# A change to a kernel

A Trainium2 kernel in raw Bass. Each change is traced through the code before it is run; then its result is given, and at the end why.

## The inputs

From the reference program:

~~~python
D_MODEL = 2048
BATCH = 1
SEQ = 512
DEPTH = 1
D_INNER = D_MODEL
GLA_WIDTH = D_INNER // 2
GLA_HEADS = 4
GLA_HEAD_V = GLA_WIDTH // GLA_HEADS
GLA_HEAD_K = GLA_HEAD_V // 2
GLA_KEY_WIDTH = GLA_HEADS * GLA_HEAD_K
GLA_LOWRANK = 16
GLA_TAU = 16.0
HGRN_WIDTH = D_INNER - GLA_WIDTH
HGRN_EXPAND = 128
HGRN_HEADS = HGRN_WIDTH // HGRN_EXPAND
HGRN_HEAD_V = HGRN_WIDTH // HGRN_HEADS
CHUNK = 64
EPS = 1e-6
SPLIT_SIZES = (GLA_KEY_WIDTH, GLA_KEY_WIDTH, GLA_WIDTH, GLA_WIDTH, GLA_LOWRANK,
               HGRN_WIDTH, HGRN_WIDTH, HGRN_WIDTH, HGRN_WIDTH)
D_PROJ = sum(SPLIT_SIZES)
kernel_name = "hymba_gla_hgrn2_parallel_layer"
_drawn_inputs = setup_inputs
def setup_inputs(seed: int = 0) -> dict:
    key = jax.random.key(seed)
    ks = jax.random.split(key, 12)
    f32 = jnp.float32
    x = jax.random.normal(ks[0], (BATCH, SEQ, D_MODEL), f32)
    norm_w = 1.0 + 0.02 * jax.random.normal(ks[1], (DEPTH, D_MODEL), f32)
    w_in = jax.random.normal(ks[2], (DEPTH, D_MODEL, D_PROJ), f32) * D_MODEL ** -0.5
    gla_w_up = jax.random.normal(ks[3], (DEPTH, GLA_LOWRANK, GLA_KEY_WIDTH), f32) * GLA_LOWRANK ** -0.5
    gla_b_up = 0.1 * jax.random.normal(ks[4], (DEPTH, GLA_KEY_WIDTH), f32)
    gla_norm_w = 1.0 + 0.02 * jax.random.normal(ks[5], (DEPTH, GLA_WIDTH), f32)
    hgrn_lb_logits = 0.5 * jax.random.normal(ks[6], (DEPTH + 1, HGRN_WIDTH), f32)
    hgrn_norm_w = 1.0 + 0.02 * jax.random.normal(ks[7], (DEPTH, HGRN_WIDTH), f32)
    w_out = jax.random.normal(ks[8], (DEPTH, D_INNER, D_MODEL), f32) * D_INNER ** -0.5
    final_norm_w = 1.0 + 0.02 * jax.random.normal(ks[9], (D_MODEL,), f32)
    return {"x": x, "norm_w": norm_w, "w_in": w_in, "gla_w_up": gla_w_up,
            "gla_b_up": gla_b_up, "gla_norm_w": gla_norm_w,
            "hgrn_lb_logits": hgrn_lb_logits, "hgrn_norm_w": hgrn_norm_w,
            "w_out": w_out, "final_norm_w": final_norm_w}
def setup_inputs(seed=0):
    import zlib
    import numpy as np
    out = dict(_drawn_inputs(seed))
    spreads = {}
    factors = {'gla_b_up': 3.589, 'gla_norm_w': 7.445, 'hgrn_norm_w': 7.912, 'final_norm_w': 2.786}
    for name, (base, spread) in spreads.items():
        noise = np.random.default_rng([zlib.crc32(name.encode()), seed]).standard_normal(out[name].shape)
        drawn = base * np.exp(spread * noise) if base else spread * noise
        out[name] = __import__('jax').numpy.asarray(drawn.astype(out[name].dtype))
    for name, factor in factors.items():
        out[name] = (out[name] * factor).astype(out[name].dtype)
    return out
~~~

## The kernel

This version passes the check below. Parts that the changes do not touch are left out, as marked.

~~~python
from contextlib import ExitStack
import concourse.bass as bass
from concourse import mybir
ALU = mybir.AluOpType
ACT = mybir.ActivationFunctionType
F32 = mybir.dt.float32
F32R = mybir.dt.float32r
U8 = mybir.dt.uint8
P = 128
T = 512
D = 2048
NT = T // P
KT = D // P
GLA_H, HG_H = 4, 8
LOWRANK = 16
TAU = 16.0
EPS = 1e-6
SCALE = float(P) ** -0.5
GW = 512
PK = 2
NP = KT // PK
RAW, SPL = 2, 4
LEAD = 3
C_GQ, C_GK, C_GV, C_GG = 0, 512, 1024, 2048
C_LR = 3072
C_HQ, C_HF, C_HI, C_HG = 3088, 4112, 5136, 6160
G_V, G_A, G_C, G_D, G_E, G_F, G_END = 0, 2, 4, 8, 10, 14, 18
HP = NP // 2
LNEXP = "natural_log_exp_and_others"
# ... lines 30 to 35 stand in the diff
KEYS = [P, P - 4, P - 4, P - 16, P // 2 + 2, P // 2 + 2]
LATER = [(0, 3 * QUAD), (P * 3 // 4, 2 * QUAD), (P * 5 // 4, QUAD)]
QW = P * 3 // 2
KL = [0, 1, 1, 0, 1, 0]
T_HQ, T_HF, T_GA = 8, 16, 20
LN_SHIFT = 2
F_N = G_F * NP
HT = T // 2
OPERANDS = [("S1", 0), ("A11", 0), ("S3", 0), ("S2", 0), ("A11", 1), ("S3", 1), ("A12", 0), ("A22", 0), ("S4", 0),
            ("A12", 1), ("S1", 1), ("S2", 1), ("A22", 1), ("S4", 1)]
SUMS = [("S3", 0), ("S1", 0), ("S2", 0), ("S3", 1), ("S4", 0), ("S1", 1), ("S2", 1), ("S4", 1)]
PRODUCTS = [("Z", "A11"), ("W", "A12"), ("X", "A11"), ("Y", "S1"), ("X", "S2"), ("W", "A22"), ("Y", "S4"), ("X", "S3"),
            ("Z", "S2"), ("Y", "S1"), ("Z", "S3"), ("W", "A22"), ("Y", "S4"), ("X", "A12")]
ADDS_ON = (4, 6, 7, 8, 10, 12)
TAKEN_FIRST = {4: 2, 5: 1, 6: 3, 7: 4, 8: 0, 9: 6, 10: 8, 11: 5, 12: 9, 13: 7}
BLOCKS = {"B11": (0, 0), "B12": (0, 1), "B21": (1, 0), "B22": (1, 1)}
COPIED = [("X1", "B11"), ("X3", "B12"), ("X2", "B22"), ("X4", "B21")]
ADDED = [("X1", "B12"), ("X3", "B22"), ("X2", "X1"), ("X4", "X2")]
XS = [name for name, _ in COPIED]
WEIGHTS = [(1, "B11"), (0, "B21"), (0, "B11"), (0, "X1"), (0, "X2"), (0, "X4"), (0, "B22"), (0, "X3"),
# ... lines 56 to 60 left out
NPROD = len(PRODUCTS)
# ... lines 62 to 68 left out
    def __init__(self, eng, sem, i=0, per=0):
        self.eng, self.sem, self.i, self.per, self.n = eng, sem, i, per, 0
# ... lines 71 to 75 left out
def hymba_kernel(nc, x, norm_w, w_in, gla_w_up, gla_b_up, gla_norm_w, lb_logits, hgrn_norm_w, w_out,
                 final_norm_w, out):
    with ExitStack() as ctx:
# ... lines 79 to 84 left out
        def sem(name):
            return ctx.enter_context(nc.semaphore(name))
        h_hi = sb("h_hi", [P, KT, T], F32R)
        h_lo = sb("h_lo", [P, KT, T], F32R)
# ... lines 89 to 91 left out
        feat = sb("feat", [P, 24, T])
        val = sb("val", [P, NT, 1024])
        bcum = sb("bcum", [P, T])
        gdec = sb("gdec", [P, T])
        ex_all = sb("ex", [P, 4 * T])
        ex = [ex_all[:, i * T:(i + 1) * T] for i in range(4)]
        eq4 = ex_all[:, 2 * T:2 * T + NT * QW]
        kl = [sb(f"kl{i}", [P, T]) for i in range(2)]
        ql = [sb("ql0", [P, T]), sb("ql1", [P, T // 2])]
# ... lines 101 to 103 left out
        att = sb("att", [P, T])
        state = sb("state", [P, 3 * P])
        vst = [sb(f"vst{i}", [P, NT, P]) for i in range(2)]
        sq_lo = sb("sq_lo", [P, T], F32R)
        dec = sb("dec", [P, 2])
        lrw = sb("lrw", [P, KT, 2 * LOWRANK], F32R)
        reset = sb("reset", [P, T], U8)
        mask0 = sb("mask0", [P, P], U8)
        mask_q = sb("mask_q", [P, 3, P // (4 * QUAD)], U8)
        mask16 = sb("mask16", [P, T // 2], U8)
# ... lines 114 to 121 left out
        rsum = sb("rsum", [P, NT])
        rs = sb("rs", [P, 4 * NT])
        sums_at = place["feat"] + 16 * T * 4
# ... lines 125 to 131 left out
        sc = [ps("sc0"), ps("sc1")]
        po = ps("po")
        st = ps("st")
        side = [sc[0], sc[1], po, st]
        xin = feat[:, 0:16, :].rearrange("p (t a) n -> p t (a n)", t=NT)
# ... lines 137 to 151 left out
        banks = {"X": main[0:2], "Y": main[2:4], "Z": sc, "W": [po, st]}
        def wslot(q):
            return raw[:, q, :, :] if q < RAW else feat[:, 8 + 2 * (q - RAW):10 + 2 * (q - RAW), :]
        def operand(name, b):
            t = slice(4 * b, 4 * b + 4)
            g, h = slice(8 + 4 * b, 12 + 4 * b), slice(0, HT)
            late = slice(HT, T)
# ... lines 159 to 174 left out
        x_in = [sem(f"x_in{t}") for t in range(NT)]
# ... lines 176 to 180 left out
        x2_in = [sem(f"x2_in{t}") for t in range(NT)]
# ... lines 182 to 191 left out
        a_step, v_step, p_step = sem("a_step"), sem("v_step"), sem("p_step")
        lb_arg, z_ok, k_ok, y_fn, ysum, yrt = (sem(n) for n in ("lb_arg", "z_ok", "k_ok", "y_fn", "ysum", "yrt"))
        mid_ok, ln_ok, s_step, norm_ok = sem("mid_ok"), sem("ln_ok"), sem("s_step"), sem("norm_ok")
        sc_seen, qe_ok = sem("sc_seen"), sem("qe_ok")
        quad_ok = sem("quad_ok")
        xss = sem("xss")
        xn_ok = sem("xn_ok")
        xt_ps, xt_hi, xt_lo = sem("xt_ps"), sem("xt_hi"), sem("xt_lo")
        par_ps = sem("par_ps")
        lb_e = sem("lb_e")
        lrw_hi, lrw_ok, lr_ps, lr_ok = sem("lrw_hi"), sem("lrw_ok"), sem("lr_ps"), sem("lr_ok")
        lr_hi = sem("lr_hi")
        z_ps, z_abs = sem("z_ps"), sem("z_abs")
        hi_ok, lo_ok, piece_done = sem("hi_ok"), sem("lo_ok"), sem("piece_done")
        full = sem("full")
        free = [sem(f"free{c}") for c in range(4)]
        g_ok = sem("g_ok")
        gate_ok = sem("gate_ok")
        nb_ps, nb_ok, nb_ok_act, y_sq = sem("nb_ps"), sem("nb_ok"), sem("nb_ok_act"), sem("y_sq")
# ... lines 211 to 216 stand in the diff
        po_read, sq_sum = sem("po_read"), sem("sq_sum")
        yss, yn = sem("yss"), sem("yn")
        def op_count(name, b):
            return OPERANDS.index((name, b)) + 1
        def sum_count(name, b):
            return SUMS.index((name, b)) + 1
        def weight_piece(pair, name, q):
            if name in XS:
                return w_sum[pair, XS.index(name), q]
            kh, nh = BLOCKS[name]
            r0, c0 = (kh * KT // 2 + q * PK) * P, pair * D // 2 + nh * GW
            return w_out[r0:r0 + PK * P, c0:c0 + GW].rearrange("(k p) n -> p k n", p=P)
        def wait_bank(eng, G, c):
            if c < 3:
                eng.wait_ge(full, G * 3 + (c + 1))
            else:
                eng.wait_ge(piece_done, G * NP + NP)
        def queries(l):
            return ql[0 if l in (0, PACKED) else 1]
        def ms_bank(nx):
            return sc[0] if nx == 2 else po
        block = ctx.enter_context(nc.Block())
        @block.sync
        def _(sp):
# ... lines 241 to 273 left out
            for f in range(NF):
# ... lines 275 to 281 left out
                elif idx == 1:
# ... lines 283 to 300 left out
            sp.wait_ge(out_done, 2 * 16 * NT)
        @block.gpsimd
        def _(pool):
# ... lines 304 to 315 left out
            step(pool.memset(reset[:, :].rearrange("p (c n) -> p c n", c=NT)[:, :, 0:1], 0.0))
# ... lines 317 to 323 left out
            s, m = LV[3], gdec[:, 0:T // 2]
            step(pool.memset(m, 1.0))
            step(pool.affine_select(out=m, in_=m, compare_op=ALU.is_ge, fill=0.0, base=0,
                                    pattern=[[0, NT], [-2 * s, P // (2 * s)], [0, s]], channel_multiplier=1))
            step(pool.affine_select(out=m, in_=m, compare_op=ALU.is_ge, fill=0.0, base=s - 1,
                                    pattern=[[0, NT], [2 * s, P // (2 * s)], [0, s]], channel_multiplier=-1))
# ... lines 330 to 339 left out
            step(pool.memset(att[:, :], 0.0))
# ... lines 341 to 362 left out
        def _(pe):
            def products(p, c, tokens_stationary):
                s = p % SPL
                cs = slice(c * P, (c + 1) * P)
                for kk in range(PK):
# ... lines 368 to 374 left out
                    for j, (a, b) in enumerate(pairs):
                        mm = pe.matmul(main[c][:, :], a, b, start=(k == 0 and j == 0), stop=(k == KT - 1 and j == 2))
                if c == 3:
                    mm.then_inc(piece_done, 1)
                elif p == NP - 1:
                    mm.then_inc(full, 1)
# ... lines 381 to 386 left out
                        if p == 0:
                            pe.wait_ge(free[c], G * 1)
                        products(p, c, tokens_stationary)
                        for f in tasks.get(4 * p + c, ()):
                            f()
            def by_tile(G, pieces, before=lambda p, c: None, after=lambda p, c: None):
                for c in range(4):
                    for p in pieces:
                        if c == 0:
                            pe.wait_ge(lo_ok, G * NP + (p + 1))
                        before(p, c)
                        products(p, c, True)
                        after(p, c)
            def head_tasks(H, X, nx, at):
                def transposes():
                    pe.wait_ge(kd_ok, H + 1)
                    for c in range(3):
                        mm = pe.transpose(st[:, c * P:(c + 1) * P], kd[:, c * P:(c + 1) * P], ident[:, :])
                    mm.then_inc(kT_ps, 1)
                def level(l):
# ... lines 407 to 413 stand in the diff
                                               kl[1][:, c * P:c * P + KEYS[l]], eq4[:, c * QW:(c + 1) * QW],
                                               start=True, stop=True)
                            mm.then_inc(sc_ps, 1)
                            return
                        w = P if l == 0 else P // 2
                        m, at_key = KEYS[l], P // 2 if l == PACKED else P
                        for c in range(NT):
                            mm = pe.matmul(sc[l % 2][0:m, c * w:(c + 1) * w],
                                           kl[KL[l]][:, c * at_key:c * at_key + m],
                                           queries(l)[:, c * w:(c + 1) * w], start=True, stop=True)
                        mm.then_inc(sc_ps, 1)
                    return f
                def update(xx):
                    def f():
                        if xx == 0:
                            pe.wait_ge(kT_ok, H + 1)
                        pe.wait_ge(v_ok, X + (xx + 1))
                        for c in range(3):
                            mm = pe.matmul(st[:, c * P:(c + 1) * P], kdT[:, c * P:(c + 1) * P], vst[vs(xx)][:, c, :],
                                           start=True, stop=True)
                        mm.then_inc(u_ps, 1)
# ... lines 435 to 441 stand in the diff
                        elif xx:
                            pe.wait_ge(po_read, H + 1)
                        for c in range(NT):
                            cs = slice(c * P, (c + 1) * P)
                            mm = pe.matmul(po[:, cs], vst[vs(xx)][:, c, :], att[:, cs], start=True, stop=(c == 0))
                            if c:
                                before = slice((c - 1) * P, c * P)
                                mm = pe.matmul(po[:, cs], state[:, before], qe[at["slot"]][:, before],
                                               start=False, stop=True)
                        mm.then_inc(o_ps, 1)
                    return f
                def meansq():
                    pe.wait_ge(sq_cut, H + 1)
                    ms = ms_bank(nx)
                    pe.matmul(ms[:, :], ones_r[:, :], sq_hi, start=True, stop=False)
                    pe.matmul(ms[:, :], ones_r[:, :], sq_lo[:, :], start=False, stop=True).then_inc(ms_ps, 1)
                def vs(xx):
                    return xx if nx == 2 else at["slot"]
                todo = {}
                todo.setdefault(at["T"], []).append(transposes)
                for l in range(NL):
                    todo.setdefault(at["L"][l], []).append(level(l))
                for xx in range(nx):
                    todo.setdefault(at["U"][xx], []).append(update(xx))
                    todo.setdefault(at["O"][xx], []).append(outputs(xx))
                todo.setdefault(at["M"], []).append(meansq)
                return todo
# ... lines 469 to 474 left out
            def transposes(t, half):
                pe.wait_ge(xn_ok, 2 * t + half + 1)
                for j in (2 * half, 2 * half + 1):
                    if t:
                        pe.wait_ge(xt_lo, 4 * (t - 1) + j + 1)
                    for k in range(4 * j, 4 * j + 4):
                        mm = pe.transpose(side[j][:, (k % 4) * P:(k % 4 + 1) * P], xin[:, t, k * P:(k + 1) * P],
                                          ident[:, :])
                    mm.then_inc(xt_ps, 1)
# ... lines 484 to 488 left out
            def after(p, c):
# ... lines 490 to 496 left out
                elif p == 1 and c < 3:
                    for half in range(2):
                        transposes(c + 1, half)
            def filler(n):
                for _ in range(n):
                    pe.transpose(main[1][:, 0:P], ident[:, :], ident[:, :])
            def low_rank():
                pe.wait_ge(lrw_ok, 1)
                for k in range(KT):
                    pe.matmul(st[0:2 * LOWRANK, :], lrw[:, k, :], h_hi[:, k, :], start=(k == 0), stop=False)
                    mm = pe.matmul(st[0:2 * LOWRANK, :], lrw[:, k, :], h_lo[:, k, :], start=False, stop=(k == KT - 1))
                mm.then_inc(lr_ps, 1)
# ... lines 509 to 526 left out
            gla_at = dict(slot=0, T=7, L=[9, 11, 12, 14, 16, 17], U=[13, 22], O=[19, 24], M=28)
            with pe.Fori(0, 2) as i:
                for a in range(2):
                    H = i * 2 + a
                    group(i * 2 + (G_C + a), False, head_tasks(H, H * 2, 2, gla_at))
            def hg_pair(m):
                todo = {}
                for u in range(2):
                    z = 16 * u
                    at = dict(slot=u, T=z, L=[z + q for q in (1, 3, 4, 6, 8, 9)], U=[z + 3], O=[z + 10], M=z + 14)
                    todo |= head_tasks(m + (GLA_H + u), m + (8 + u), 1, at)
                return todo
# ... lines 539 to 544 left out
            def out_piece(idx, q, halves=(0, 1)):
                bank, name = PRODUCTS[idx]
                for kk in range(PK):
                    k = q * PK + kk
                    for a in halves:
                        hi, lo = stationary(name, k, a)
                        for j, (left, right) in enumerate(((hi, w_hi[:, q, kk, :]), (hi, w_lo[:, q, kk, :]),
                                                           (lo, w_hi[:, q, kk, :]))):
                            mm = pe.matmul(banks[bank][a][:, :], left, right,
                                           start=(k == 0 and j == 0 and idx not in ADDS_ON),
                                           stop=(k == KT // 2 - 1 and j == 2), skip_group_check=True)
                return mm
            pe.wait_ge(norm_ok, 16)
            for idx in range(NPROD):
# ... lines 559 to 564 left out
                for q in range(QP):
# ... lines 566 to 570 left out
                    else:
                        mm = out_piece(idx, q, (0,))
            mm.then_inc(half_done, 1)
            for q in range(QP):
                mm = out_piece(NPROD - 1, q, (1,))
            mm.then_inc(half_done, 1)
        @block.scalar
        def _(act):
            step = Steps(act, a_step)
            def split(G, p):
# ... lines 581 to 586 left out
                act.activation(w_hi[:, q % SPL, :, :], raw[:, q % RAW, :, :], ACT.Copy).then_inc(hi_ok, 1)
            def group(G, tasks, take, first=0):
# ... lines 589 to 593 left out
                for c in range(4):
                    wait_bank(act, G, c)
                    take(c)
                for f in tasks.get("end", ()):
                    f()
            def head(H, X, nx, slot, q_tile):
                def e(n_arg, dst, src, scale=1.0):
                    act.wait_ge(arg_ok, H * NARG + n_arg)
                    act.activation(dst, src, ACT.Exp, scale=scale).then_inc(exp_ok, 1)
                def decay():
# ... lines 604 to 606 left out
                                   scale=oml[:, bass.ds(m, 1)]).then_inc(g_ok, 1)
                    act.activation(r, r, ACT.Identity, bias=oml[:, bass.ds(m, 1)],
                                   scale=noml[:, bass.ds(m, 1)]).then_inc(k_ok, 1)
                def early():
                    e(2, ex[2][:, 0:3 * P], ex[2][:, 0:3 * P])
                    e(2, ex[3][:, 0:3 * P], bcum[:, P:T])
                    e(3, ex[1][:, :], ex[0][:, :], -1.0)
                    e(3, ex[0][:, :], ex[0][:, :])
                def values():
                    for xx in range(nx):
                        col = (X + xx) * P if nx == 2 else (X - 8) * P
                        act.activation(vst[xx if nx == 2 else slot][:, :, :], val[:, :, bass.ds(col, P)],
                                       ACT.Copy).then_inc(v_ok, 1)
                def level(l):
                    def f():
                        e(N_ARG[l], ex[EXL[l]][:, :], ex[EXL[l]][:, :])
                    return f
                def quads():
                    e(4, kl[1][:, :], kl[1][:, :])
                    e(4, eq4, eq4)
# ... lines 627 to 632 stand in the diff
                        act.activation(feat[:, q_tile + xx, :], po[:, :], ACT.Copy)
                        if nx == 2 and xx == 0:
                            act.activation(sq_first, po[:, :], ACT.Square).then_inc(po_read, 1)
                            return
                        if nx == 1:
                            act.activation(sq_hi, po[:, :], ACT.Square).then_inc(o_ok, 1)
                            act.wait_ge(o_ok, H + 1)
                        act.activation(po[:, :], po[:, :], ACT.Square).then_inc(sq_ok, 1)
                        if nx == 2:
                            act.wait_ge(sq_sum, H + 1)
                            act.activation(sq_hi, po[:, :], ACT.Copy).then_inc(o_ok, 1)
                    return f
                def rstd():
                    act.wait_ge(ms_ps, H + 1)
                    ms = ms_bank(nx)
                    act.activation(ms[:, :], ms[:, :], ACT.Ln, bias=cst[:, 0:1],
# ... lines 649 to 655 stand in the diff
                act.wait_ge(nb_ps, j + 1)
                act.activation(nwb[:, j * 512:(j + 1) * 512], main[j][:, :], ACT.Copy).then_inc(nb_ok_act, 1)
            def squares(t):
                act.wait_ge(x_in[t], 16)
                step(act.activation(junk, xin[:, t, :], ACT.Square, accum_out=rs[:, t:t + 1]))
                step(act.activation(rs[:, t:t + 1], rs[:, t:t + 1], ACT.Sqrt, bias=cst[:, 2:3], scale=1.0 / D))
                act.sem_inc(xss, 1)
            def highs(t, js=range(4)):
                for j in js:
                    act.wait_ge(xt_ps, 4 * t + j + 1)
                    act.activation(h_hi[:, 4 * j:4 * j + 4, t * P:(t + 1) * P],
                                   side[j][:, :].rearrange("p (a n) -> p a n", a=4), ACT.Copy).then_inc(xt_hi, 1)
            squares(0)
            split(0, -3)
            broadcast(2)
            highs(0, [0])
            broadcast(3)
            split(0, -2)
            highs(0, [1])
            squares(1)
# ... lines 676 to 691 left out
            step(act.activation(lrw[:, :, 0:LOWRANK], lr_raw, ACT.Copy))
# ... lines 693 to 698 left out
            def low_rank():
# ... lines 700 to 702 left out
                act.activation(lr3[0:n, :], st[0:n, :], ACT.Copy)
                act.activation(lr3[2 * n:3 * n, :], st[0:n, :], ACT.Copy)
                act.activation(wup3[n:2 * n, :], wup[0:n, :], ACT.Copy)
                act.activation(wup3[0:n, :], wup[0:n, :], ACT.Copy).then_inc(lr_hi, 1)
            def decays():
                for h, bank in enumerate(side):
                    act.wait_ge(z_ps, h + 1)
                    if h >= 2:
                        act.wait_ge(z_ok, h - 1)
                    t = ex[2 + h % 2][:, :]
                    step(act.activation(t, bank[:, :], ACT.Abs, bias=par[:, R_BUP + h:R_BUP + h + 1]))
                    step(act.activation(t, t, ACT.Exp, scale=-1.0))
                    step(act.activation(t, t, ACT.Ln, bias=cst[:, 3:4]))
                    act.sem_inc(z_abs, 1)
            def store(tile, scale=1.0, func=ACT.Copy):
                def f(c):
                    act.activation(feat[:, tile(c), :], main[c][:, :], func, scale=scale).then_inc(free[c], 1)
                return f
            group(0, {}, lambda c: None, 1)
            group(1, {0: [bounds], 3: [low_rank], 5: [decays]}, lambda c: None)
            group(G_A, {}, store(lambda c: 2 * c, SCALE))
            group(G_A + 1, {}, store(lambda c: 2 * c + 1))
            def gla_steps(H):
# ... lines 726 to 732 stand in the diff
                      store(lambda c: i * 4 + (T_HF + c), 1.0, ACT.Sigmoid))
                act.preload_act_table_set(LNEXP)
            def hg_head(m, u):
                return head(m + (GLA_H + u), m + (8 + u), 1, u % 2, m + (8 + u))
            def hg_pair(m, more=True):
                hs = [hg_head(m, u) for u in range(3 if more else 2)]
                todo = {}
                for u in range(2):
# ... lines 741 to 747 stand in the diff
                    todo["end"] = [lambda: act.preload_act_table_set(LNEXP)]
                todo.setdefault("end", []).append(h["rstd"])
                return todo
            def silu(c):
                act.activation(main[c][:, :], main[c][:, :], ACT.Silu).then_inc(gate_ok, 1)
            h0 = hg_head(0, 0)
            group(G_D, {4: [h0["decay"], h0["early"]]}, lambda c: None)
            for c in range(4):
                act.wait_ge(free[c], G_D + 1)
            group(G_D + 1, hg_pair(0), lambda c: None)
            for c in range(4):
                act.wait_ge(free[c], G_D + 2)
            with act.Fori(0, 2) as i:
                group(i + G_E, hg_pair(i * 2 + 2), silu)
            group(G_E + 2, hg_pair(6, False), silu)
            def high(name, b):
                def f():
                    if name[0] == "S":
                        act.wait_ge(sum_ok, sum_count(name, b))
# ... lines 767 to 769 left out
                    value, hi, _ = operand(name, b)
                    act.activation(hi, value, ACT.Copy).then_inc(op_hi, 1)
# ... lines 772 to 775 left out
            def out_split(f):
# ... lines 777 to 785 left out
                act.activation(w_hi[:, q, :, :], src, ACT.Copy).then_inc(hi_ok, 1)
# ... lines 787 to 805 left out
            def root(t, j):
                def f():
                    last = rs[:, 4 * t + 2:4 * t + 3]
                    act.wait_ge(y_pre, j + 1)
                    step(act.activation(last, last, ACT.Sqrt, bias=rsum[:, t:t + 1], scale=1.0 / D))
                    act.sem_inc(yrt, 1)
                return f
            def scaled(t, j):
                def f():
                    act.wait_ge(y_fn, j + 1)
                    act.activation(y[t][:, p0], y[t][:, p0], ACT.Copy,
                                   scale=rs[:, 4 * t + 2:4 * t + 3]).then_inc(y_left, 1)
                return f
            todo = {0: [high("A12", 1)], 1: [high("S1", 1)], 2: [high("S2", 1)], 3: [high("A22", 1)],
# ... lines 820 to 824 left out
            for f in range(LEAD, NF + LEAD):
                out_split(f)
                for g in todo.get(f - LEAD, ()):
# ... lines 828 to 833 left out
        def _(dve):
# ... lines 835 to 842 left out
            def group(G, tasks, take, first=0):
# ... lines 844 to 848 left out
                for c in range(4):
                    wait_bank(dve, G, c)
                    take(c)
                for f in tasks.get("end", ()):
                    f()
            def head(H, X, nx, slot, q_tile, k_tile, g_tile):
                q, k = feat[:, q_tile, :], feat[:, k_tile, :]
                def halves(ap, s):
                    v = ap.rearrange("p (b two s) -> p b two s", two=2, s=s)
                    return v[:, :, 0, :], v[:, :, 1, :]
# ... lines 859 to 863 left out
                def quad_args():
                    dve.wait_ge(qe_ok, H + 1)
                    b4 = bcum[:, :].rearrange("p (b r) -> p b r", r=QUAD)
                    dve.tensor_tensor(kl[1][:, :].rearrange("p (b r) -> p b r", r=QUAD),
                                      b4[:, :, QUAD - 1:QUAD].to_broadcast([P, T // QUAD, QUAD]), b4, ALU.subtract)
                    b = groups(bcum[:, :])
                    for v, (at, w) in enumerate(LATER):
                        ref = b[:, :, :, QUAD * v + QUAD - 1:QUAD * v + QUAD]
                        mm = dve.tensor_tensor(later(eq4, at, w), b[:, :, :, 4 * QUAD - w:],
                                               ref.to_broadcast([P, NT, P // (4 * QUAD), w]), ALU.subtract)
                    mm.then_inc(arg_ok, 1)
                def quad_scale():
                    dve.wait_ge(exp_ok, H * NEXP + 6)
                    dve.tensor_tensor(kl[1][:, :], k, kl[1][:, :], ALU.mult)
                    for v, (at, w) in enumerate(LATER):
                        mm = dve.tensor_tensor(later(eq4, at, w), groups(q)[:, :, :, 4 * QUAD - w:],
                                               later(eq4, at, w), ALU.mult)
                    mm.then_inc(lvl_ok, 2)
                def arg(l):
                    s = LV[l]
                    bk, bq = halves(bcum[:, :], s)
                    ek, eq = halves(ex[EXL[l]][:, :], s)
                    ref = bk[:, :, s - 1:s].to_broadcast([P, T // (2 * s), s])
                    dve.wait_ge(lvl_ok, H * NL + (4 if l == 5 else 1))
                    dve.tensor_tensor(ek, ref, bk, ALU.subtract)
                    dve.tensor_tensor(eq, bq, ref, ALU.subtract).then_inc(arg_ok, 1)
                def scale(l):
                    s = LV[l]
                    dve.wait_ge(exp_ok, H * NEXP + N_EXP[l])
                    kh, _ = halves(k, s)
                    _, qh = halves(q, s)
                    ek, eq = halves(ex[EXL[l]][:, :], s)
                    keys, _ = halves(kl[KL[l]][:, :], s)
                    if l == PACKED:
                        keys = kl[KL[l]][:, 0:T // 2].rearrange("p (b s) -> p b s", s=s)
                    dve.tensor_tensor(keys, kh, ek, ALU.mult)
                    dve.tensor_tensor(queries(l)[:, 0:T // 2].rearrange("p (b s) -> p b s", s=s), qh, eq,
# ... lines 901 to 907 stand in the diff
                        dve.copy_predicated(
                            att[:, :].rearrange("p (c n) -> p c n", c=NT),
                            mask0[:, :].rearrange("p (o n) -> p o n", o=1).to_broadcast([P, NT, P]),
                            sc[0][:, :].rearrange("p (c n) -> p c n", c=NT)).then_inc(sc_ok, 1)
                    elif l in (1, 2):
                        half = slice((l - 1) * T // 2, l * T // 2)
                        for v, (at, w) in enumerate(LATER):
                            to = groups(att[:, half])[:, :, :, 4 * QUAD - w:]
                            got = later(sc[l % 2][:, 0:2 * QW], at, w)
                            seen = mask_q[:, v, :].rearrange("p (o g r) -> p o g r", o=1, r=1)
                            if v:
                                dve.wait_ge(quad_ok, H * 4 + 2 * (l - 1) + v)
# ... lines 920 to 944 stand in the diff
                    dve.tensor_tensor_scan(bcum[:, :], reset[:, :], gdec[:, :] if nx == 1 else feat[:, g_tile, :],
                                           0.0, ALU.mult, ALU.add).then_inc(arg_ok, 1)
                def ends():
                    dve.wait_ge(arg_ok, H * NARG + 1)
                    bc = bcum[:, :].rearrange("p (c n) -> p c n", c=NT)[:, 0:3, :]
                    dve.tensor_tensor(ex[2][:, 0:3 * P].rearrange("p (c n) -> p c n", c=3),
                                      bc[:, :, P - 1:P].to_broadcast([P, 3, P]), bc, ALU.subtract).then_inc(arg_ok, 1)
                    b4 = bcum[:, :].rearrange("p (b r) -> p b r", r=4)
                    dve.tensor_tensor(mid, b4[:, :, 1], b4[:, :, 2], ALU.add).then_inc(mid_ok, 1)
                    dve.wait_ge(mid_ok, H + 1)
                    dve.scalar_tensor_tensor(out=ex[0][:, :].rearrange("p (b r) -> p b r", r=4),
                                             in0=mid.rearrange("p (b o) -> p b o", o=1).to_broadcast([P, P, 4]),
                                             scalar=-0.5, in1=b4, op0=ALU.mult, op1=ALU.add).then_inc(arg_ok, 1)
                def early():
                    if nx == 1:
                        dve.wait_ge(k_ok, X - 7)
                    dve.wait_ge(exp_ok, H * NEXP + 1)
                    dve.wait_ge(arg_ok, H * NARG + 3)
                    dve.tensor_tensor(kd[:, :], k[:, 0:3 * P], ex[2][:, 0:3 * P], ALU.mult).then_inc(kd_ok, 1)
                    dve.wait_ge(exp_ok, H * NEXP + 2)
                    dve.tensor_tensor(qe[slot][:, :], q[:, P:T], ex[3][:, 0:3 * P], ALU.mult)
                    dve.tensor_copy(dec[:, :], ex[3][:, 0:2 * P].rearrange("p (c n) -> p c n", c=2)[:, :, P - 1]).then_inc(qe_ok, 1)
                    quad_args()
                    dve.wait_ge(exp_ok, H * NEXP + 3)
                    dve.tensor_tensor(kl[0][:, :], k, ex[1][:, :], ALU.mult)
                    dve.wait_ge(exp_ok, H * NEXP + 4)
                    dve.tensor_tensor(ql[0][:, :], q, ex[0][:, :], ALU.mult).then_inc(lvl_ok, 1)
                    arg(3)
                def states(xx):
                    def f():
                        dve.wait_ge(u_ps, X + (xx + 1))
                        dve.tensor_copy(state[:, 0:P], st[:, 0:P]).then_inc(s_step, 1)
                        for c in (1, 2):
                            dve.wait_ge(s_step, (X + xx) * 2 + c)
                            dve.scalar_tensor_tensor(out=state[:, c * P:(c + 1) * P], in0=state[:, (c - 1) * P:c * P],
                                                     scalar=dec[:, c - 1:c], in1=st[:, c * P:(c + 1) * P],
                                                     op0=ALU.mult, op1=ALU.add).then_inc(s_step if c == 1 else s_ok, 1)
                    return f
                def cut():
                    dve.wait_ge(sq_ok, H + 1)
                    if nx == 2:
                        dve.tensor_tensor(po[:, :], po[:, :], sq_first, ALU.add).then_inc(sq_sum, 1)
                        dve.wait_ge(o_ok, H + 1)
                        dve.wait_ge(sq_sum, H + 1)
                    dve.tensor_tensor(sq_lo[:, :], po[:, :], sq_hi, ALU.subtract).then_inc(sq_cut, 1)
                def norm():
                    dve.wait_ge(rstd_ok, H + 1)
                    for xx in range(nx):
                        o = feat[:, q_tile + xx, :]
                        dve.scalar_tensor_tensor(out=o, in0=o, scalar=par[:, bass.ds(X + (R_GNW + xx), 1)],
# ... lines 995 to 1001 stand in the diff
            dve.sem_inc(cst_ok, 1)
            dve.wait_ge(ones_ok, 1)
            dve.tensor_copy(ones_r[:, :], ones).then_inc(onesr_ok, 1)
            def normalise(t, half):
                h = slice(half * D // 2, (half + 1) * D // 2)
                if half == 0:
                    dve.wait_ge(xss, t + 1)
                    step(dve.reciprocal(rs[:, t:t + 1], rs[:, t:t + 1]))
                dve.scalar_tensor_tensor(out=xin[:, t, h], in0=xin[:, t, h], scalar=rs[:, t:t + 1], in1=nwb[:, h],
                                         op0=ALU.mult, op1=ALU.mult).then_inc(xn_ok, 1)
            def lows(t, js=range(4)):
                for j in js:
                    dve.wait_ge(xt_hi, 4 * t + j + 1)
                    h = (slice(None), slice(4 * j, 4 * j + 4), slice(t * P, (t + 1) * P))
                    dve.tensor_tensor(h_lo[h], side[j][:, :].rearrange("p (a n) -> p a n", a=4), h_hi[h],
                                      ALU.subtract).then_inc(xt_lo, 1)
            for j in range(2):
                dve.wait_ge(nb_ps, j + 1)
                dve.tensor_copy(nwb[:, j * 512:(j + 1) * 512], main[j][:, :]).then_inc(nb_ok, 1)
# ... lines 1021 to 1041 left out
            def values(half):
# ... lines 1043 to 1045 left out
            group(0, {}, values(0), 1)
# ... lines 1047 to 1060 left out
            dve.wait_ge(consts, 2)
            def decays():
                for h, bank in enumerate(side):
                    dve.wait_ge(z_abs, h + 1)
                    step(dve.tensor_scalar(gdec[:, :], bank[:, :], par[:, R_BUP + h:R_BUP + h + 1], 0.0, ALU.add,
                                           ALU.min))
                    g = feat[:, T_GA + h, :]
                    step(dve.tensor_tensor(g, gdec[:, :], ex[2 + h % 2][:, :], ALU.subtract))
                    dve.sem_inc(z_ok, 1)
                    step(dve.tensor_scalar(g, g, 1.0 / TAU, G_MIN, ALU.mult, ALU.max))
            def low_rank():
                n = 2 * LOWRANK
                dve.wait_ge(lr_hi, 1)
                dve.tensor_tensor(lr3[n:2 * n, :], st[0:n, :], lr3[0:n, :], ALU.subtract)
                dve.tensor_tensor(wup3[2 * n:3 * n, :], wup[0:n, :], wup3[0:n, :], ALU.subtract).then_inc(lr_ok, 1)
            group(1, {3: [low_rank], 5: [decays]}, values(1))
            group(G_A, {}, lambda c: None)
            group(G_A + 1, {}, lambda c: None)
            def gla_steps(H):
                h = head(H, H * 2, 2, 0, H * 2, H * 2 + 1, H + T_GA)
# ... lines 1081 to 1087 stand in the diff
            def hg_head(m, u):
                return head(m + (GLA_H + u), m + (8 + u), 1, u % 2, m + (T_HQ + u), m + (T_HF + u), None)
            def hg_pair(m, more=True):
                hs = [hg_head(m, u) for u in range(3 if more else 2)]
                todo = {}
                for u in range(2):
                    h, nxt, z = hs[u], hs[u + 1:u + 2], 4 * u
# ... lines 1095 to 1101 stand in the diff
            def gates(e):
                def f(c):
                    dve.wait_ge(gate_ok, e * 4 + (c + 1))
                    dve.wait_ge(norm_ok, e * 4 + (c + 1))
                    o = feat[:, e * 4 + c, :]
                    dve.tensor_tensor(o, o, main[c][:, :], ALU.mult).then_inc(free[c], 1)
                return f
            h0 = hg_head(0, 0)
            group(G_D, {4: [h0["args"], h0["ends"], h0["early"]]}, values(0))
            group(G_D + 1, hg_pair(0), values(1))
            with dve.Fori(0, 2) as i:
                group(i + G_E, hg_pair(i * 2 + 2), gates(i))
            group(G_E + 2, hg_pair(6, False), gates(2))
            def low(name, b):
                def f():
                    value, hi, lo = operand(name, b)
                    dve.wait_ge(op_hi, op_count(name, b))
                    dve.tensor_tensor(lo, value, hi, ALU.subtract).then_inc(op_lo, 1)
                return f
            def summed(name, b):
                t, g = slice(4 * b, 4 * b + 4), slice(8 + 4 * b, 12 + 4 * b)
                a11, a21, a12, a22 = feat[:, t, 0:HT], feat[:, t, HT:T], feat[:, g, 0:HT], feat[:, g, HT:T]
                def f():
# ... lines 1125 to 1128 left out
                    elif name == "S1":
# ... lines 1130 to 1132 left out
                    elif name == "S2":
# ... lines 1134 to 1152 left out
            def take(idx):
                def f():
# ... lines 1155 to 1157 left out
                    for half, quarter, sign in TAKES[idx]:
                        for a in range(2):
# ... lines 1160 to 1163 left out
                            mm = dve.tensor_tensor(o, o, banks[PRODUCTS[idx][0]][a][:, :],
                                                   ALU.add if sign > 0 else ALU.subtract)
                    mm.then_inc(taken, 1)
# ... lines 1167 to 1193 left out
            def inverse(t, j):
                def f():
                    last = rs[:, 4 * t + 2:4 * t + 3]
                    dve.wait_ge(yrt, j + 1)
                    step(dve.reciprocal(last, last))
# ... lines 1199 to 1205 left out
            todo = {0: [low("A12", 1), summed("S1", 1)], 1: [summed("S2", 1)], 2: [low("S1", 1)], 3: [low("S2", 1)],
# ... lines 1207 to 1211 left out
            for f in range(LEAD, NF + LEAD):
                out_split(f)
                if f >= QP + LEAD and (f - LEAD) % QP == 0:
                    take((f - LEAD) // QP - 1)()
                for g in todo.get(f - LEAD, ()):
# ... lines 1217 to 1222 left out
def kernel(x, norm_w, w_in, gla_w_up, gla_b_up, gla_norm_w, hgrn_lb_logits, hgrn_norm_w, w_out, final_norm_w):
# ... lines 1224 to 1226 left out
    given = {
        "x": np.asarray(x).reshape(T, D), "norm_w": np.asarray(norm_w).reshape(D),
# ... lines 1229 to 1235 left out
    arrays, args = {}, {}
    for name, a in given.items():
        a = np.ascontiguousarray(a)
        arrays[f"in_{name}"] = a
        args[name] = nc.dram_tensor(f"in_{name}", a.shape, mybir.dt.from_np(a.dtype), kind="ExternalInput").ap()
    args["out"] = nc.dram_tensor("out_y", (T, D), F32, kind="ExternalOutput").ap()
    hymba_kernel(nc, **args)
    r = run_bass_kernel_spmd(nc, [arrays], core_ids=[0])
    return r.results[0]["out_y"].reshape(1, T, D)
~~~

## The check

Each version is built for the chip and then run in the instruction-level simulator with its race detector on. The run must end, and the outputs must be finite and agree with the reference within bounds. A version can fail by a data race, a semaphore race, a deadlock, NaN or inf, wrong values, a read of memory that it has not written, or a refusal by the build. The simulator fills memory that was never written with NaN and refuses most reads of bytes that still belong to an earlier tile. The race detector takes semaphore waits and drains, with what follows from them, as order. Queue order serves between TensorE's matmuls and transposes, except in the row-tile case below; on another engine it does not order a compute instruction's write after an earlier compute instruction's read, whatever the distance. It also counts as data races, when nothing orders them, two engines on one PSUM bank and 32-partition quadrant, reads included; two matmuls from different row tiles of one tiling mode into one bank and quadrant; and two Pool instructions in which different Q7 cores both read or both write the same 16 partitions, the cores being counted from each operand's start partition. A wait on an engine's compute instruction covers its earlier compute instructions. Most reads of SBUF or PSUM bytes last written under another tensor's name are refused, padding included.

## Change 1, to the kernel above

~~~diff
--- before.py
+++ after.py
@@ -30,6 +30,7 @@
 QUAD = 4
 LV = {3: 16, 4: 32, 5: 64}
 NL, PACKED = 6, 4
+NEAR, FAR = 4, 2
 NEXP, NARG = 9, 7
 N_EXP, N_ARG = {3: 7, 4: 8, 5: 9}, {3: 5, 4: 6, 5: 7}
 R_LOG, R_BUP, R_GNW, R_HNW, R_END = 0, 16, 20, 28, 36
@@ -211,6 +212,7 @@
         arg_ok, exp_ok, kd_ok = sem("arg_ok"), sem("exp_ok"), sem("kd_ok")
         kT_ps, kT_ok, v_ok = sem("kT_ps"), sem("kT_ok"), sem("v_ok")
         lvl_ok, sc_ps, sc_ok = sem("lvl_ok"), sem("sc_ps"), sem("sc_ok")
+        far_ok = sem("far_ok")
         u_ps, s_ok, o_ps = sem("u_ps"), sem("s_ok"), sem("o_ps")
         sq_ok, ms_ps, rstd_ok = sem("sq_ok"), sem("ms_ps"), sem("rstd_ok")
         sq_cut, o_ok = sem("sq_cut"), sem("o_ok")
@@ -407,7 +409,9 @@
                     def f():
                         pe.wait_ge(lvl_ok, H * NL + (l + 1))
                         if l >= 2:
-                            pe.wait_ge(sc_ok, H * NL + (l - 1))
+                            pe.wait_ge(sc_ok, H * NEAR + (l - 1))
+                        else:
+                            pe.wait_ge(far_ok, H * FAR)
                         if l in (1, 2):
                             for c in (2 * l - 2, 2 * l - 1):
                                 mm = pe.matmul(sc[l % 2][0:KEYS[l], c % 2 * QW:(c % 2 + 1) * QW],
@@ -435,7 +439,8 @@
                     return f
                 def outputs(xx):
                     def f():
-                        pe.wait_ge(sc_ok, H * NL + NL)
+                        pe.wait_ge(sc_ok, H * NEAR + NEAR)
+                        pe.wait_ge(far_ok, H * FAR + FAR)
                         pe.wait_ge(s_ok, X + (xx + 1))
                         if nx == 1:
                             pe.wait_ge(norm_ok, X * 1)
@@ -627,6 +632,22 @@
                 def keys():
                     act.wait_ge(kT_ps, H + 1)
                     act.activation(kdT[:, :], st[:, 0:3 * P], ACT.Copy).then_inc(kT_ok, 1)
+                def far():
+                    s = LV[PACKED]
+                    act.wait_ge(sc_ps, H * NL + PACKED + 1)
+                    act.wait_ge(sc_ok, H * NEAR + NEAR)
+                    for b in range(2):
+                        to = att[2 * b * s:(2 * b + 1) * s, :].rearrange("p (c n) -> p c n", c=NT)
+                        got = sc[PACKED % 2][b * s:(b + 1) * s, 0:T // 2].rearrange("p (c n) -> p c n", c=NT)
+                        mm = act.activation(to[:, :, (2 * b + 1) * s:(2 * b + 2) * s], got[:, :, b * s:(b + 1) * s],
+                                            ACT.Copy)
+                    mm.then_inc(far_ok, 1)
+                def last():
+                    s = P // 2
+                    act.wait_ge(sc_ps, H * NL + NL)
+                    to = att[0:s, :].rearrange("p (c n) -> p c n", c=NT)[:, :, s:]
+                    act.activation(to, sc[1][0:s, 0:T // 2].rearrange("p (c n) -> p c n", c=NT),
+                                   ACT.Copy).then_inc(far_ok, 1)
                 def take(xx):
                     def f():
                         act.wait_ge(o_ps, X + (xx + 1))
@@ -649,7 +670,7 @@
                                    scale=2.0 ** -LN_SHIFT / (P * nx)).then_inc(ln_ok, 1)
                     act.wait_ge(ln_ok, H + 1)
                     act.activation(ms[:, :], ms[:, :], ACT.Exp, bias=cst[:, 1:2], scale=-0.5).then_inc(rstd_ok, 1)
-                return dict(decay=decay, early=early, values=values, level=level, quads=quads, keys=keys, take=take, rstd=rstd)
+                return dict(decay=decay, early=early, values=values, level=level, quads=quads, far=far, last=last, keys=keys, take=take, rstd=rstd)
             act.preload_act_table_set("sqrt_and_others")
             act.wait_ge(cst_ok, 1)
             def broadcast(j):
@@ -726,7 +747,7 @@
                 h = head(H, H * 2, 2, 0, H * 2)
                 lv = h["level"]
                 return {0: [h["early"], h["values"]], 1: [h["quads"], h["keys"], lv(3)], 2: [lv(4), lv(5)],
-                        4: [h["take"](0)], 5: [h["take"](1)], 7: [h["rstd"]]}
+                        4: [h["far"], h["last"], h["take"](0)], 5: [h["take"](1)], 7: [h["rstd"]]}
             with act.Fori(0, 2) as i:
                 group(i * 2 + G_C, gla_steps(i * 2), store(lambda c: i * 4 + (T_HQ + c), SCALE))
                 group(i * 2 + (G_C + 1), gla_steps(i * 2 + 1),
@@ -741,7 +762,8 @@
                     h, nxt, lv, z = hs[u], hs[u + 1:u + 2], hs[u]["level"], 4 * u
                     todo[z] = [h["quads"], h["values"], h["keys"], lv(3)]
                     todo[z + 1] = [lv(4), lv(5)]
-                    todo[z + 2] = [f for x in nxt for f in (x["decay"], x["early"])] + [h["take"](0)]
+                    todo[z + 2] = ([h["far"]] + [x["decay"] for x in nxt] + [h["last"]] + [x["early"] for x in nxt]
+                                   + [h["take"](0)])
                     if u == 0:
                         todo[z + 3] = [h["rstd"]]
                 if not (isinstance(m, int) and m == 0):
@@ -901,7 +923,7 @@
                                       ALU.mult).then_inc(lvl_ok, 1)
                 def scores(l):
                     if l:
-                        dve.wait_ge(sc_ok, H * NL + l)
+                        dve.wait_ge(sc_ok, H * NEAR + l)
                     dve.wait_ge(sc_ps, H * NL + (l + 1))
                     dve.sem_inc(sc_seen, 1)
                     if l == 0:
@@ -920,25 +942,14 @@
                                 dve.sem_inc(sc_seen, 1)
                             dve.copy_predicated(to, seen.to_broadcast([P, 2, P // (4 * QUAD), w]),
                                                 got).then_inc(quad_ok if v < 2 else sc_ok, 1)
-                    elif l == PACKED:
-                        s = LV[l]
-                        for b in range(2):
-                            to = att[2 * b * s:(2 * b + 1) * s, :].rearrange("p (c n) -> p c n", c=NT)
-                            got = sc[l % 2][b * s:(b + 1) * s, 0:T // 2].rearrange("p (c n) -> p c n", c=NT)
-                            mm = dve.tensor_copy(to[:, :, (2 * b + 1) * s:(2 * b + 2) * s],
-                                                 got[:, :, b * s:(b + 1) * s])
-                        mm.then_inc(sc_ok, 1)
-                    elif l < PACKED:
+                    else:
                         s, m = LV[l], KEYS[l]
                         _, a = halves(att[0:m, :], s)
                         got = sc[l % 2][0:m, 0:T // 2].rearrange("p (b s) -> p b s", s=s)
                         dve.copy_predicated(a, mask16[0:m, :].rearrange("p (b s) -> p b s", s=s),
                                             got).then_inc(sc_ok, 1)
-                    else:
-                        s = P // 2
-                        _, a = halves(att[0:s, :], s)
-                        got = sc[l % 2][0:s, 0:T // 2].rearrange("p (b s) -> p b s", s=s)
-                        dve.tensor_copy(a, got).then_inc(sc_ok, 1)
+                def read():
+                    dve.wait_ge(sc_ps, H * NL + NL)
                 def args():
                     if nx == 1:
                         dve.wait_ge(g_ok, X - 7)
@@ -995,7 +1006,7 @@
                                                  in1=ms_bank(nx)[:, :], op0=ALU.mult, op1=ALU.mult).then_inc(norm_ok, 1)
                 def of(f):
                     return lambda l: lambda: f(l)
-                return dict(quads=quad_scale, args=args, ends=ends, early=early, norm=norm, states=states, cut=cut, arg=of(arg),
+                return dict(quads=quad_scale, read=read, args=args, ends=ends, early=early, norm=norm, states=states, cut=cut, arg=of(arg),
                             scale=of(scale), scores=of(scores))
             for j, v in enumerate((EPS * 2.0 ** -LN_SHIFT, -0.5 * LN_SHIFT * LN2, EPS, 1.0)):
                 step(dve.memset(cst[:, j:j + 1], v))
@@ -1081,7 +1092,7 @@
                 ar, sl, cp = h["arg"], h["scale"], h["scores"]
                 return {0: [h["args"], h["ends"], h["early"]], 1: [h["quads"], ar(4), cp(0), sl(3), ar(5)],
                         2: [cp(1), cp(2), sl(4), h["states"](0), cp(3), sl(5)],
-                        3: [cp(4), cp(5)], 5: [h["states"](1), h["cut"]], 7: [h["norm"]]}
+                        5: [h["states"](1), h["cut"]], 7: [h["read"], h["norm"]]}
             with dve.Fori(0, 2) as i:
                 group(i * 2 + G_C, gla_steps(i * 2), lambda c: None)
                 group(i * 2 + (G_C + 1), gla_steps(i * 2 + 1), lambda c: None)
@@ -1095,7 +1106,7 @@
                     ar, sl, cp = h["arg"], h["scale"], h["scores"]
                     todo[z] = [h["quads"], ar(4), cp(0), sl(3), ar(5)]
                     todo[z + 1] = [cp(1), cp(2), sl(4), h["states"](0), cp(3), sl(5)]
-                    todo[z + 2] = ([cp(4)] + [x["args"] for x in nxt] + [cp(5)]
+                    todo[z + 2] = ([x["args"] for x in nxt] + [h["read"]]
                                    + [f for x in nxt for f in (x["ends"], x["early"])] + [h["cut"]])
                     todo[z + 3 if u == 0 else "end"] = [h["norm"]]
                 return todo
~~~

### Trace

**1. Hunks.**
- Constants: `NEAR, FAR = 4, 2`.
- New semaphore `far_ok`.
- PE `level`: `sc_ok` waits use `H * NEAR`; levels 0 and 1 wait `far_ok >= H * FAR`.
- PE `outputs`: waits `sc_ok` to `H * NEAR + NEAR` and `far_ok` to `H * FAR + FAR`.
- ACT: new `far` (`sc[0]` to `att`) and `last` (`sc[1]` to `att`); the returned dict grows.
- ACT schedules: GLA slot 4 and HGRN slot z+2 take them, the next head's `decay` sitting between them.
- DVE `scores`: `sc_ok` rescaled, branches for levels 4 and 5 removed; new `read` is a bare wait on `sc_ps`.
- DVE schedules: `cp(4)` and `cp(5)` go; `read` stands in GLA slot 7 and HGRN z+2.

**2. Count of `sc_ok`.** Per head `scores(0)` gives 1. Levels 1 and 2 give 1 each, since only v=2 takes `quad_ok if v < 2 else sc_ok`. Level 3 gives 1. That is 4 = NEAR. The final `else` is reached by l=3 only, because no schedule calls `cp(4)` or `cp(5)`. For H=0 PE waits for 1, 2, 3, 4 at levels 2, 3, 4, 5; for H=5 it waits for 21, 22, 23, 24; for H=11, 45 to 48. Each means that the score two levels earlier, in the same bank, was read. `far_ok` gains 1 in `far` (second copy) and 1 in `last`, so 2 = FAR. H=0 waits for 0, H=11 for 22, and its `outputs` for 24. No printed wait keeps the old scale.

**3. Are the new ACT operands legal and equal to the old ones?** `far`: s=32. For b=0 it writes `att` rows 0:32, columns 32:64 of each chunk, from `sc[0]` rows 0:32, columns 0:32 of each 64. For b=1 it writes rows 64:96, columns 96:128, from rows 32:64, columns 32:64. Both sides are [32, 4, 32]. `last` writes rows 0:64, columns 64:128 from `sc[1][0:64, 0:256]` seen as [64, 4, 64]. These match the removed DVE copies, `halves(att, 64)` giving the same columns. ScalarE reads PSUM and writes SBUF in fp32. The shift from partition 32 to 64 starts on quadrant bounds, and the kernel already copies `st[0:n, :]` to `lr3[2 * n:3 * n, :]` on ACT. The Trainium skill's page "ScalarE: Activation LUTs" says that copy is in every table set, so the ln/exp set in force serves. Level 4 writes 66 rows and level 5 writes 66, so all rows read are written.

**4. Do ACT writes to `att` race with DVE's masked writes?** `scores(0)` spans all of `att`, and level 3 spans rows 0:112 including columns 48:64 and 112:128, which overlap. `far` waits `act.wait_ge(sc_ok, H * NEAR + NEAR)`, after the level-3 copy. `last` follows that wait on the same queue. `far` and `last` touch disjoint bytes, so their own order does not matter. In the other direction, the next head's `scores(0)` has no `sc_ok` wait. It waits `sc_ps >= 6(H+1)+1`, and that level-0 matmul stood behind `far_ok >= 2(H+1)`. For H=0, DVE waits for 7, after PE saw `far_ok` 2. Ordered.

**5. ACT writes `att` while PE still reads it for the previous head?** `outputs` of head H-1 come before level 4 of head H in PE order (GLA 24 of the earlier group against 16 of the next; HGRN 10 against 24). `far` waits for level 4's `sc_ps`, which covers PE's earlier instructions. The same head's `outputs` wait `far_ok` for 2H+2, which covers both halves of `far` and `last`.

**6. PSUM banks.** `far` reads `sc[0]` after level 4 ended. DVE's last read of `sc[0]`, level 2, lies under the `sc_ok` wait. PE's level 5 may then be writing `sc[1]`, a different bank. `last` waits for all six `sc_ps` before reading `sc[1]`, and DVE's level-3 read of it is already covered. The next writer of `sc[0]` is `meansq` in GLA, behind `sq_cut`, itself behind ACT's `sq_ok`, which comes after `far`. Otherwise it is level 0, behind `far_ok`; level 1 likewise for `sc[1]`. The final products in bank Z wait `norm_ok` 16, later still. Level 0 against the previous GLA norm reading `sc[0]`: `lvl_ok` of the new head comes from DVE after that norm. No overlap remains.

**7. Which waits left with `cp(4)`, `cp(5)`?** `cp(5)` used to tell DVE that PE had finished with `kl`, `ql` and `eq4`. In HGRN the order is now `args`, `read`, `ends`, `early`. `args` runs before `read`; could its scan into `bcum` overtake a reader? ACT's read of `bcum` is behind the `exp_ok` waits already taken. DVE's own reads in `arg(5)` are closed by `sl(5)`, which waits `exp_ok` +9, and ACT's level 5 had waited for that `arg_ok`. PE does not read `bcum`. The earlier scan's reads of `gdec` are covered by ACT's `arg_ok` waits. The few lines of `args` before the scan stood before `cp(5)` already. `ends` writes `ex[2]`, inside `eq4`, and `early` writes `kl[0]`, `kl[1]` and `ql[0]`, all after `read` has seen 6H+6. In GLA, `read` in slot 7 precedes the next group's `args`; between slots 3 and 7 DVE writes, besides its weight splits, only `state`, `po`, `sq_lo`, none read by a level.

**8. ACT `take` overwrites q (and k in GLA) in `feat`. Is `sl(5)` still before it?** `sl(5)` now follows the last `sc_ok` increment, so `sc_ok` does not cover it. Its `lvl_ok` increment does: PE level 5 waits `H * NL + 6`, `outputs` follow on PE, and `take` waits `o_ps`. Closed by `lvl_ok`.

**9. Deadlock, GLA.** PE reaches level 4 at 16, level 5 at 17, outputs at 19. These levels need DVE slot 2 and ACT slot 2 only. ACT slot 4 then runs `far`, `last`, `take(0)`. Any weight split with LEAD=3 up to piece 7 waits for piece 3 at the latest, finished before index 16. So `far_ok` arrives while PE waits at 19, and only then does ACT wait `o_ps`.

**10. Deadlock, HGRN.** PE levels 4 and 5 stand at 8 and 9, outputs at 10. ACT slot 2: `far`, next `decay`, `last`, next `early`, `take`. DVE `args` waits `g_ok`, given by `decay`, after `far`, which needs only near scores and level 4. `read` needs level 5, whose inputs are done in slot 1. ACT `early` needs `ends`, after `read`; `last` precedes `early`, so PE's `far_ok` never depends on it. With u=1 all shift by 16 and 4 alike. The last head has an empty `nxt`, leaving `far`, `last`, `take` against `read`, `cut`. No cycle.

**11. Semaphore races.** `far_ok` is raised only by ACT, `sc_ok` only by DVE, `sc_ps` only by PE, all rising without clears. `sc_seen` gets fewer increments now; no printed line waits on it, and lines left out cannot be judged.

**12. Forecast.** No fault was found. The riskiest new access is ACT's write into `att` beside DVE's masked writes of this head and the next. The wait on `sc_ok` at `H * NEAR + NEAR` closes the first, and PE's `far_ok >= H * FAR` before level 0 closes the second. What remains open is an unseen wait on an old count. A pass is expected.

Verdict before the run: it passes the check (chance of passing: 88 in 100).

### Result

The version passed the check. It also gave the right result on a Trainium2 chip.

## Why change 1 passed

A near version failed with a data race:

~~~text
RaceCondition: Single-core race (core 0)
WRITE(att) without proper synchronization with prior op WRITE(att) which is DVE instruction #144, but this WRITE is only synchronized with DVE instructions through #140.
Prior Instruction I-6454 : DVE CopyPredicated out=[dt.float32@att_set+16:[[512, 112], [32, 16], [1, 16]]] in=[dt.uint8@mask16_set:[[256, 112], [1, 256]], dt.float32@sc1_set:[[512, 112], [1, 256]]]  update:S[sc_ok]++1
Current Instruction I-4900 : ACT Activation wait:S[sc_ps]>=R[Activation_tmp_4897] out=[dt.float32@att_set+32:[[512, 32], [128, 4], [1, 32]]] in=[dt.float32@sc0_set:[[512, 32], [64, 4], [1, 32]], 0, 1, 0] func=ActivationFunctionType.Copy 
~~~

From that version to this one:

~~~diff
--- before.py
+++ after.py
@@ -636,4 +636,5 @@
                     s = LV[PACKED]
                     act.wait_ge(sc_ps, H * NL + PACKED + 1)
+                    act.wait_ge(sc_ok, H * NEAR + NEAR)
                     for b in range(2):
                         to = att[2 * b * s:(2 * b + 1) * s, :].rearrange("p (c n) -> p c n", c=NT)
~~~

The riskiest place is `far`, which moves the level-4 copy into `att` from DVE to ACT. DVE's level-3 `copy_predicated` has an output pattern over 112 rows and columns 16:32, 48:64, 80:96 and 112:128 of each chunk. The first copy in `far` writes rows 0:32, columns 32:64, so both name columns 48:64.

`act.wait_ge(sc_ps, H * NL + PACKED + 1)` does not order the pair. The level-4 matmul waits for `sc_ok` only at `H * NEAR + 3`, the level-2 copy. Its `lvl_ok` comes from `sl(4)`, which stands before `cp(3)`. The added `act.wait_ge(sc_ok, H * NEAR + NEAR)` reaches the fourth increment, made by level 3.

The near version lacks only that line. Its message names I-6454, the 112-row copy masked by `mask16` with `sc_ok` as update, and I-4900, the ACT copy to `att_set+32`. ACT was synchronized with DVE only through #140, while the earlier write was #144. Before the change both writes were on DVE, and each score waited on `sc_ok` for the one before.

The rule, from the message and the stated check: overlapping writes on two engines need a wait that covers the first. The next head's level 0 is held by `pe.wait_ge(far_ok, H * FAR)`. A version without that wait is not run.

The trace in hindsight. The forecast was right. Step 4 decided it: it found the overlap at columns 48:64 and the `sc_ok` wait that orders it, the same pair that the near message names.

The recount agrees: four `sc_ok` and two `far_ok` increments per head, waits of 21 to 24 at H=5 and 45 to 48 at H=11.

Step 7 rests partly, for what DVE writes between slots, on left-out lines of its `group`. Step 9 rests on the left-out weight splits, and step 11 on unseen waits for `sc_seen`. The pass settles these for the checker, and the separate chip run gave the right result.

To carry over. When one of several overlapping writes to a buffer moves to another engine, check that its wait covers the last earlier write on the old engine. A producer's semaphore such as `sc_ps` may cover only an older one.
